# A change to a kernel

A Trainium2 kernel in Tile. Each change is traced through the code before it is run; then its result is given, and at the end why.

## The inputs

From the reference program:

~~~python
D_MODEL = 2048
BATCH = 1
SEQ = 256
DEPTH = 1
PLE_DIM = 256
BLK = 128
EPS = 1e-6
A_HEAD_DIM = 128
A_WIDTH = D_MODEL // 2
A_HEADS = A_WIDTH // A_HEAD_DIM
A_BRANCHES = ((128, 1), (512, 4), (2048, 16))
B_HEAD_DIM = 64
B_WIDTH = D_MODEL - A_WIDTH
B_HEADS = B_WIDTH // B_HEAD_DIM
B_GROUP = 8
B_KV_HEADS = B_HEADS // B_GROUP
B_WINDOW = 128
MIX_WIDTH = A_WIDTH + B_WIDTH
IN_COLS = 3 * A_WIDTH + B_WIDTH + 2 * B_KV_HEADS * B_HEAD_DIM
N_GROUPS = 4
EXPERTS_PER_GROUP = 8
N_EXPERTS = N_GROUPS * EXPERTS_PER_GROUP
TOP_K = 2
D_EXPERT = D_MODEL // 8
kernel_name = "hymba_dilated_sinkswa_hiermoe_ple"
_drawn_inputs = setup_inputs
def setup_inputs(seed: int = 0) -> dict:
    key = jax.random.key(seed)
    ks = jax.random.split(key, 20)
    def nrm(k, shape, scale):
        return jax.random.normal(k, shape, jnp.float32) * scale
    return {
        "x": nrm(ks[0], (BATCH, SEQ, D_MODEL), 1.0),
        "p": nrm(ks[1], (DEPTH, BATCH, SEQ, PLE_DIM), 1.0),
        "w_in": nrm(ks[2], (DEPTH, D_MODEL, IN_COLS), D_MODEL ** -0.5),
        "w_out": nrm(ks[3], (DEPTH, MIX_WIDTH, D_MODEL), MIX_WIDTH ** -0.5),
        "sinks": nrm(ks[4], (DEPTH, B_HEADS), 1.0),
        "g_mix": 1.0 + nrm(ks[5], (DEPTH, D_MODEL), 0.02),
        "g_moe": 1.0 + nrm(ks[6], (DEPTH, D_MODEL), 0.02),
        "g_ple": 1.0 + nrm(ks[7], (DEPTH, D_MODEL), 0.02),
        "g_final": 1.0 + nrm(ks[8], (D_MODEL,), 0.02),
        "w_grp": nrm(ks[9], (DEPTH, D_MODEL, N_GROUPS), D_MODEL ** -0.5),
        "b_grp": nrm(ks[10], (DEPTH, N_GROUPS), 0.01),
        "w_exp": nrm(ks[11], (DEPTH, D_MODEL, N_GROUPS, EXPERTS_PER_GROUP), D_MODEL ** -0.5),
        "b_exp": nrm(ks[12], (DEPTH, N_GROUPS, EXPERTS_PER_GROUP), 0.01),
        "w_gate": nrm(ks[13], (DEPTH, N_EXPERTS, D_MODEL, D_EXPERT), D_MODEL ** -0.5),
        "w_up": nrm(ks[14], (DEPTH, N_EXPERTS, D_MODEL, D_EXPERT), D_MODEL ** -0.5),
        "w_down": nrm(ks[15], (DEPTH, N_EXPERTS, D_EXPERT, D_MODEL), D_EXPERT ** -0.5),
        "w_ple": nrm(ks[16], (DEPTH, PLE_DIM, D_MODEL), PLE_DIM ** -0.5),
        "w_ple_gate": nrm(ks[17], (DEPTH, D_MODEL, D_MODEL), D_MODEL ** -0.5),
    }
def setup_inputs(seed=0):
    import zlib
    import numpy as np
    out = dict(_drawn_inputs(seed))
    spreads = {}
    factors = {'g_ple': 39.959, 'g_final': 8.194, 'b_grp': 5.384, 'b_exp': 4.703}
    for name, (base, spread) in spreads.items():
        noise = np.random.default_rng([zlib.crc32(name.encode()), seed]).standard_normal(out[name].shape)
        drawn = base * np.exp(spread * noise) if base else spread * noise
        out[name] = __import__('jax').numpy.asarray(drawn.astype(out[name].dtype))
    for name, factor in factors.items():
        out[name] = (out[name] * factor).astype(out[name].dtype)
    return out
~~~

## The kernel

This version passes the check below. Parts that the changes do not touch are left out, as marked.

~~~python
import math
import numpy as np
import concourse.bass as bass
import concourse.tile as tile
from concourse import bacc, bass_utils, mybir
from concourse._compat import with_exitstack
from concourse.masks import make_identity
F32 = mybir.dt.float32
F32R = mybir.dt.float32r
BF16 = mybir.dt.bfloat16
I32 = mybir.dt.int32
U32 = mybir.dt.uint32
# ... lines 13 to 15 left out
PSUM = bass.MemoryType.PSUM
P = 128
S = 256
D = 2048
NT = 2
NC = D // P
# ... lines 22 to 24 left out
BP = BH // 2
NG = 4
EPG = 8
NE = NG * EPG
GW = 8
NL = GW + NE
DE = 256
CAP = 32
PLE = 256
EPS = 1e-6
BIG = 1.0e30
RUSH = ((0, 0, 0, 0, 0), (20, 20, 40, 20, 20))
CUT = (2, 4, 7, 8)
LAST = (1, 1)
# ... lines 39 to 56 stand in the diff
        self.nc, self.slots, self.turn = nc, [], 0
    def grow(self, pool, n):
        self.slots += [[self.turn + 0.5, pool] for _ in range(n)]
    def tile(self, shape, name, dtype=F32, keep=False):
        self.turn += 1
        slot = min(self.slots, key=lambda s: s[0])
        slot[0] = math.inf if keep else self.turn
        self.last = slot
        return slot[1].tile(shape, dtype, name=name, tag="w")
    def load(self, view, shape, name, keep=False):
        w = self.tile(shape, name, keep=keep)
        self.nc.sync.dma_start(w, view)
        return w
    def free(self, slots):
        for slot in slots:
            slot[0] = self.turn + 0.5
@with_exitstack
def layer(ctx, tc, T, out):
# ... lines 75 to 82 stand in the diff
    eps = const.tile([P, 1], F32, name="eps")
    iota0 = const.tile([P, NE], F32, name="iota0")
    iota1 = const.tile([P, NE], F32, name="iota1")
    ones_b = const.tile([P, P], BF16, name="ones_b")
    triu_b = const.tile([P, P], BF16, name="triu_b")
    gmoe = const.tile([P, NC], F32, name="gmoe")
    gmoe_r = const.tile([P, NC], F32, name="gmoe_r")
    wcomb = const.tile([P, NT, NE], F32, name="wcomb")
    rank = const.tile([P, NT, NE], F32, name="rank")
    rstd1 = const.tile([P, NT], F32, name="rstd1")
    cnt_i = const.tile([P, 1], I32, name="cnt_i")
# ... lines 94 to 98 left out
    ring1 = ctx.enter_context(tc.tile_pool(name="ring1", bufs=8))
    ring = Ring(nc)
    ring.grow(ring1, 8)
    mixed = Ring(nc)
    mixed.grow(ctx.enter_context(tc.tile_pool(name="mixed", bufs=4, reuse_waits="tile")), 4)
    mix_hi, mix_lo = zip(*[[mixed.tile([P, NC // 2, S], "mixed", F32R) for _ in range(2)] for _ in range(2)][::-1])
    pool_mix = tc.tile_pool(name="mix", bufs=1, reuse_waits="tile")
    mix = pool_mix.__enter__()
    gmix = mix.tile([P, NC], F32, name="gmix")
    sink = mix.tile([P, BH], F32, name="sink")
    nsink = mix.tile([P, BH], F32, name="nsink")
    wr = mix.tile([P, NC * NL + 96 - NL], F32, name="wr")
    wr_v = wr[:, 0 : NC * NL].rearrange("p (b c n) -> p b c n", b=4, c=4)
    def rows4(v):
        return v.rearrange("(b p c) -> p b c", b=4, c=4)
# ... lines 114 to 120 stand in the diff
        for t in range(NT):
# ... lines 122 to 128 stand in the diff
    G.dma_start(brt[:, 0:NG], T["b_grp"].to_broadcast([P, NG]))
    G.dma_start(brt[:, GW:NL], T["b_exp"].rearrange("o g e -> o (g e)").to_broadcast([P, NE]))
    V.memset(eps, EPS)
    V.memset(brt[:, NG:GW], -BIG)
    def router_setup():
        G.memset(wr[:, NC * NL :], 0.0)
        G.memset(wr_v[:, :, :, NG:GW], 0.0)
        for b in range(4):
            rows = slice(b * 512, (b + 1) * 512)
            nc.sync.dma_start(wr_v[:, b, :, 0:NG], T["w_grp"][0][rows].rearrange("(p c) g -> p c g", c=4))
            nc.sync.dma_start(wr_v[:, b, :, GW:NL], T["w_exp"][0][rows].rearrange("(p c) g e -> p c (g e)", c=4))
        triu = qkv.tile([P, P], F32, name="triu", tag="bias", bufs=4)
        G.memset(triu, 1.0)
        G.affine_select(triu, triu, [[1, P]], ALU.is_ge, 0.0, base=0, channel_multiplier=-1)
        G.iota(iota0, [[1, NE]], base=0, channel_multiplier=0, allow_small_or_imprecise_dtypes=True)
        G.iota(iota1, [[1, NE]], base=1, channel_multiplier=0, allow_small_or_imprecise_dtypes=True)
# ... lines 145 to 190 left out
            tp = ps_at.tile([P, 2, S], F32, name="tp", tag="S", bufs=2)
# ... lines 192 to 212 left out
        A.activation(rstd0, rstd0, AF.Sqrt, bias=eps, scale=1.0 / D)
        V.reciprocal(rstd0, rstd0)
    def input_factor_rows():
        tp = ps_at.tile([P, 2, S], F32, name="tp", tag="S", bufs=2)
# ... lines 217 to 228 left out
    def chunk(ps, c, whl, n, token_major):
        wh, wl = whl
        if token_major:
            for t in range(NT):
                o = ps[:, t * n : (t + 1) * n]
# ... lines 234 to 237 left out
                PE.matmul(o, xl, wh[:, :n], start=False, stop=(c == NC - 1), skip_group_check=True)
        else:
            for f in range(n // P):
                o = ps[:, f * S : (f + 1) * S]
                fh = wh[:, f * P : (f + 1) * P]
                fl = wl[:, f * P : (f + 1) * P]
                PE.matmul(o, fh, xn_hi[:, c, :], start=(c == 0 and f % 2 == 0), stop=False, skip_group_check=True)
                PE.matmul(o, fh, xn_lo[:, c, :], start=False, stop=False, skip_group_check=True)
                PE.matmul(o, fl, xn_hi[:, c, :], start=False, stop=(c == NC - 1), skip_group_check=True)
# ... lines 247 to 253 stand in the diff
        nb = 512 // n
        ws = list(ws)
        ahead = list(ahead)
        for b0 in range(0, 4, nb):
            w = ws.pop(0) if ws else load_columns(col, n, b0, nb)
            for k in range(4 * nb):
                whl = ahead.pop(0) if ahead else split_w(w[:, k // 4, k % 4, :], n)
                chunk(ps, 4 * b0 + k, whl, n, token_major)
        return ps
    def scaled(dst, ps, scale, first=0):
        n, m = dst.shape[1:]
        V.scalar_tensor_tensor(
            dst, ps, scale, rb[:, first : first + m].unsqueeze(1).to_broadcast([P, n, m]), ALU.mult, ALU.mult
# ... lines 267 to 284 left out
    with tc.manual_schedule():
        ps = ps_mm.tile([P, 1024], F32, name="ps", tag="mm")
# ... lines 287 to 289 left out
        for _ in range(START[0]):
# ... lines 291 to 293 left out
        for _ in range(START[1]):
            PE.matmul(idle[:, 0:P], ones, ones, start=True, stop=True)
        ahead = [cut(n) for n in range(3)]
# ... lines 297 to 312 left out
    ps = projection(KB, 256, False, kv_w, ahead)
    kf = qkv.tile([P, S], F32, name="kf", tag="bias", bufs=4)
    V.tensor_tensor(kf, ps[:, 0:S], rb, ALU.mult)
    for g in range(2):
        gs = slice(64 * g, 64 * g + 64)
        for i in range(2):
            rows = slice(64 * i, 64 * i + 64)
            A.activation(k_hi[rows, g, :], kf[gs], AF.Copy)
            V.tensor_copy(kpad[rows, g, i, :], kf[gs, 0:P])
        for i in range(2):
            rows = slice(64 * i, 64 * i + 64)
# ... lines 324 to 326 left out
    tp = ps_at.tile([P, 2, S], F32, name="tp", tag="S", bufs=2)
# ... lines 328 to 349 left out
        tp = ps_at.tile([P, 512], F32, name="tpp", tag="T")
# ... lines 351 to 408 left out
    for half in range(2):
# ... lines 410 to 412 left out
        pairs = iter(range(BP) if half == 0 else ())
        for _, j in zip(range(3), pairs):
            pair_b(j)
        proj_fm(QA + 512 * half, qa, -(128.0 ** -0.5))
        for _, j in zip(range(3), pairs):
            pair_b(j)
        proj_fm(KA + 512 * half, ka, 1.0)
        for j in pairs:
            pair_b(j)
        ps = projection(VA + 512 * half, 512, True)
        for t in range(NT):
            A.activation(va[:, t, :], ps[:, t * 512 : (t + 1) * 512], AF.Copy, scale=rstd0[:, t : t + 1])
        for i in range(4):
            head_a(4 * half + i, qa, ka, va, i)
        if half == 0:
            with tc.manual_schedule():
                router_setup()
    pool_xn.__exit__(None, None, None)
    ring.grow(ctx.enter_context(tc.tile_pool(name="ring2", bufs=4, side="right", reuse_waits="tile")), 4)
    pool_qkv.__exit__(None, None, None)
    ring.grow(ctx.enter_context(tc.tile_pool(name="ring3", bufs=6, side="right", reuse_waits="tile")), 6)
# ... lines 434 to 447 stand in the diff
                for t in range(NT):
                    o = ps[:, t * 512 : (t + 1) * 512]
                    mh, ml = (m[kc // 8][:, kc % 8, t * P : (t + 1) * P] for m in (mix_hi, mix_lo))
# ... lines 451 to 453 left out
    def out_rows(cb):
        ps = outs[cb]
        for t in range(NT):
            hb = h[:, t, cb * 512 : (cb + 1) * 512]
            V.tensor_tensor(hb, ps[:, t * 512 : (t + 1) * 512], hb, ALU.add)
            hb_v = hb.rearrange("p (q c) -> p c q", c=4)
            tp = ps_at.tile([P, 4, P], F32, name="tp", tag="S", bufs=2)
# ... lines 461 to 474 left out
    for cb in range(2):
# ... lines 476 to 492 left out
    ha = ctx.enter_context(tc.tile_pool(name="hacc", bufs=1, reuse_waits="tile"))
    hid_all = ha.tile([P, NE // 4, 2, P], F32, name="hid_all")
    acc = [ha.tile([P, NT, 512], F32, name="acc0")]
    pool_exs = tc.tile_pool(name="exs", bufs=1, reuse_waits="tile")
    exs = pool_exs.__enter__()
    pool_ex = tc.tile_pool(name="ex", bufs=1, reuse_waits="tile")
    exq = pool_ex.__enter__()
    ss = const.tile([P, NT], F32, name="ss")
    V.tensor_reduce(ss, ss4, AX.X, ALU.add)
    A.activation(rstd1, ss, AF.Sqrt, bias=eps, scale=1.0 / D)
# ... lines 503 to 518 left out
    psk = ctx.enter_context(tc.tile_pool(name="ps_ks", bufs=1, space=PSUM, reuse_waits="tile"))
# ... lines 520 to 523 left out
        for _ in range(n):
# ... lines 525 to 557 left out
    def weights():
        V.tensor_scalar(ngm, gmax[:, :, 0], -1.0, None, ALU.mult)
        for t in both:
            A.activation(ohg[:, t, :], L[:, t, 0:NG], AF.Exp, bias=ngm[:, t : t + 1], accum_out=pg[:, t : t + 1])
        V.reciprocal(pg, pg)
        V.tensor_tensor(ex, emax[:, :, 1], emax[:, :, 0], ALU.subtract)
        A.activation(ex, ex, AF.Exp)
        V.tensor_scalar(w1, ex, 1.0, None, ALU.add)
        V.reciprocal(w1, w1)
        V.tensor_tensor(w1, w1, pg, ALU.mult)
        V.tensor_tensor(w2, w1, ex, ALU.mult)
        for t in both:
            V.tensor_scalar(wcomb[:, t, :], eq[:, t, 1, :], w2[:, t : t + 1], None, ALU.mult)
            V.scalar_tensor_tensor(wcomb[:, t, :], eq[:, t, 0, :], w1[:, t : t + 1], wcomb[:, t, :], ALU.mult, ALU.add)
        PE.matmul(cu[:, 2 * NE : 3 * NE], ones_b, M[:, 0, :], start=False, stop=False, skip_group_check=True)
        PE.matmul(cu[:, 2 * NE : 3 * NE], ones_b, M[:, 1, :], start=False, stop=True, skip_group_check=True)
        V.tensor_reduce(cmax, cu[:, 2 * NE : 3 * NE], AX.X, ALU.max)
        V.tensor_copy(cnt_i, cmax)
    gple = brt[:, 0:NC]
    w_gate = T["w_gate"][0]
    w_up = T["w_up"][0]
    w_down = T["w_down"][0]
    h_v = h.rearrange("p t (q c) -> p t c q", c=NC)
    io4 = iota1.unsqueeze(1).to_broadcast([P, 4, CAP])
    n_groups = NE // 4
    def spread(v, t, g):
        return v[:, t, 4 * g : 4 * g + 4].unsqueeze(2).to_broadcast([P, 4, CAP])
    def take(steps, n):
        for _ in zip(range(n), steps):
            pass
    def gather_rows(g):
        gr = exq.tile([P, NT, P], F32, name="gr", tag="gr")
        for t in range(NT):
            V.tensor_tensor(gr[:, t, :].rearrange("p (e r) -> p e r", e=4), spread(rank, t, g), io4, ALU.is_equal)
            V.tensor_scalar(gr[:, t, :], gr[:, t, :], rstd1[:, t : t + 1], None, ALU.mult)
        return gr
    def gather(g, xg):
        gr = gather_rows(g)
        for c in range(0, NC, 4):
            px = pse.tile([P, 4, P], F32, name="px", tag="px")
            for k in range(4):
# ... lines 599 to 604 stand in the diff
        def part(b):
            ps = pse.tile([P, 512], F32, name="px0", tag="px")
            for t in range(NT):
                PE.matmul(ps, gr[:, t, :], h[:, t, 512 * b : 512 * b + 512], start=(t == 0), stop=(t == 1))
            held[b] = acc[0][:, b % 2, :]
            if b % 2:
                V.tensor_copy(held[b], ps)
            else:
                A.copy(held[b], ps)
        def turn(b):
            rows_v = held[b].rearrange("p (q c) -> p c q", c=4)
            tp = psk.tile([P, 4, P], F32, name="px1", tag="sc", bufs=2)
            for c in range(4):
                PE.transpose(tp[:, c, :], rows_v[:, c, :], ident)
            gv = gmoe_r[:, 4 * b : 4 * b + 4]
            V.tensor_tensor(xg[:, 4 * b : 4 * b + 4, :], tp, gv.unsqueeze(2).to_broadcast([P, 4, P]), ALU.mult)
        return part, turn
    def load_half(g, k, i):
        parts = []
        name, v = (("wg", w_gate), ("wu", w_up))[k]
        for q in range(4):
            e = 4 * g + q
            if (g, k, i, q) == (0, 1, 1, 3):
                w = hid_all.rearrange("p g c r -> p (g c r)").rearrange("p (c f) -> p c f", f=DE)
            else:
                w = ring.tile([P, NC // 2, DE], name)
            if g:
                nc.sync.dma_start(w, v[e].rearrange("(p c) f -> p c f", c=NC)[:, 8 * i : 8 * i + 8, :])
            else:
                nc.sync.dma_start(
                    w.rearrange("p (b c) f -> p b c f", b=2),
                    v[e].rearrange("(b p c) f -> p b c f", b=4, c=4)[:, 2 * i : 2 * i + 2],
# ... lines 637 to 665 stand in the diff
            gv = gw[:, t, :].rearrange("p (e r) -> p e r", e=4)
            V.tensor_tensor(gv, spread(rank, t, g), io4, ALU.is_equal)
            V.tensor_tensor(gv, gv, spread(wcomb, t, g), ALU.mult)
        tp = psk.tile([P, 512], F32, name="tpw", tag="tp")
        for t in range(NT):
# ... lines 671 to 698 stand in the diff
        V.tensor_tensor(wov, wov, wcomb, ALU.mult)
        for t in range(NT):
            mt = exq.tile([P, NC, P], F32, name="mt", tag="xg")
            for c in range(NC):
                px = pse.tile([P, P], F32, name="pxm", tag="px")
                sc = exs.tile([P, P], F32, name="scm", tag="gw")
                V.tensor_scalar(sc, h_v[:, t, c, :], rstd1[:, t : t + 1], None, ALU.mult)
                PE.transpose(px, sc, ident)
                V.tensor_scalar(mt[:, c, :], px, gmoe[:, c : c + 1], None, ALU.mult)
            with tc.For_i(0, NE, 1) as i:
                we = w1[:, 0:1]
                V.tensor_copy(we, wov[:, t, bass.ds(i, 1)])
                gu = pse.tile([P, 2, DE], F32, name="guf", tag="gu")
                for c in range(0, NC, 2):
                    for k, src in enumerate((w_gate, w_up)):
# ... lines 714 to 726 left out
                for j in range(8):
                    wd = exs.tile([P, 2, DE], F32, name="wdf", tag="y")
                    nc.sync.dma_start(wd, w_down[bass.ds(i, 1)].rearrange("o (p c) d -> p (o c) d", c=2)[:, :, DE * j : DE * j + DE])
                    sc = psk.tile([P, 512], F32, name="scf", tag="sc", bufs=2)
                    for c in range(2):
                        PE.matmul(sc[:, 0:DE], hft[:, c, :], wd[:, c, :], start=(c == 0), stop=(c == 1))
                    hb = acc[j // 2][:, t, DE * (j % 2) : DE * (j % 2) + DE]
                    V.tensor_tensor(hb, hb, sc[:, 0:DE], ALU.add)
    def embedding():
        extra = ring.tile([P, D], "late", keep=True)
        slots = [ring.last]
        pin = extra[:, 0 : D - 512].rearrange("p (t d) -> p t d", t=NT)[:, :, 0:PLE]
        pt = extra[:, D - 512 :].rearrange("p (c t) -> p c t", c=2)
        v = T["w_ple"][0].rearrange("(q c) n -> q c n", c=2)
        nc.sync.dma_start(pin, T["p"][0, 0].rearrange("(t q) d -> q t d", q=P))
        wple = []
        for c in range(2):
            wple.append(ring.load(v[:, c, :], [P, D], "wple", keep=True))
            slots.append(ring.last)
        pin_v = pin.rearrange("p t (q c) -> p t c q", c=2)
        px = psk.tile([P, 2, S], F32, name="pxp", tag="sc", bufs=2)
        for c in range(2):
            for t in range(NT):
                PE.transpose(px[:, c, t * P : (t + 1) * P], pin_v[:, t, c, :], ident)
        A.copy(pt, px)
        for n in range(8):
            t, j = n % 2, n // 2
            sc = psk.tile([P, 512], F32, name="scp", tag="sc", bufs=2)
            for c in range(2):
                PE.matmul(sc, pt[:, c, t * P : (t + 1) * P], wple[c][:, 512 * j : 512 * j + 512], start=(c == 0), stop=(c == 1))
            A.copy(emb[j // 2][:, t, 512 * (j % 2) : 512 * (j % 2) + 512], sc)
            if n == 7:
                ring.free(slots)
            yield
    def load_gain():
        for (base, n), first in zip(BLOCKS, CHUNK):
# ... lines 763 to 814 stand in the diff
    fin = ctx.enter_context(tc.tile_pool(name="fin", bufs=1, reuse_waits="tile"))
    split = ctx.enter_context(tc.tile_pool(name="split2", bufs=3, reuse_waits="tile"))
    psf = ctx.enter_context(tc.tile_pool(name="ps_fin", bufs=2, space=PSUM, reuse_waits="tile"))
    n_hi, n_lo = ([ring.tile([P, NC // 2, S], name, F32R, True) for _ in range(2)] for name in ("n_hi", "n_lo"))
    z = h
    ss4 = fin.tile([P, NT, 4], F32, name="ss4f")
    ss5 = fin.tile([P, NT, len(BLOCKS)], F32, name="ss5")
    rstd2 = fin.tile([P, NT], F32, name="rstd2")
    def block(b):
        base, n = BLOCKS[b]
        return acc[base // 512][:, :, base % 512 : base % 512 + n]
    def operand(b):
        chunks = BLOCKS[b][1] // P
        a_v = block(b).rearrange("p t (q c) -> p t c q", c=chunks)
        for c in range(0, chunks, 2):
            tp = psk.tile([P, 2, S], F32, name="tpn", tag=("tp", "sc")[c // 2], bufs=1 + c // 2)
            for k in range(2):
                for t in range(NT):
                    PE.transpose(tp[:, k, t * P : (t + 1) * P], a_v[:, t, c + k, :], ident)
            for k in range(2):
                n = CHUNK[b] + c + k
                A.activation(n_hi[n // 8][:, n % 8, :], tp[:, k, :], AF.Copy, scale=gple[:, n : n + 1])
            for k in range(2):
                n = CHUNK[b] + c + k
                V.scalar_tensor_tensor(
                    n_lo[n // 8][:, n % 8, :], tp[:, k, :], gple[:, n : n + 1], n_hi[n // 8][:, n % 8, :].bitcast(F32), ALU.mult, ALU.subtract
                )
            yield
    def squares(b):
        for t in range(NT):
# ... lines 845 to 856 stand in the diff
        PE.matmul(o, nh, whl[0], start=start, stop=False, skip_group_check=True)
        PE.matmul(o, nh, whl[1], start=False, stop=False, skip_group_check=True)
        PE.matmul(o, nl, whl[0], start=False, stop=stop, skip_group_check=True)
# ... lines 860 to 868 stand in the diff
                        if n == 3:
                            ring.free([slot])
                        yield whl
    def last_cuts(ws):
        w_hi, w_lo = ([ring.tile([P, 4, 512], name, F32R, True) for _ in range(2)] for name in ("w_hi", "w_lo"))
        for n in range(8):
            wv = ws[n // 4][:, n % 2, 512 * (n // 2 % 2) : 512 * (n // 2 % 2) + 512]
            hi, lo = w_hi[n // 4][:, n % 4, :], w_lo[n // 4][:, n % 4, :]
            A.activation(hi, wv, AF.Copy)
            (G if n in CUT_G else V).tensor_tensor(lo, wv, hi.bitcast(F32), ALU.subtract)
            yield hi, lo
    class Ahead:
        def __init__(self, pieces, n):
            self.pieces, self.n, self.ready = pieces, n, []
        def look(self, n):
            while len(self.ready) < n:
                p = next(self.pieces, None)
                if p is None:
                    break
                self.ready.append(p)
        def next(self):
# ... lines 890 to 913 stand in the diff
                                V.tensor_tensor(zb, pv, zb, ALU.add)
                        yield
    def factor(dst, ss):
        V.tensor_reduce(dst, ss, AX.X, ALU.add)
        V.tensor_scalar(dst, dst, 1.0 / D, EPS, ALU.mult, ALU.add)
        G.tensor_tensor(dst, dst, mhalf, ALU.pow)
    def finish(t, cb, ps):
        i = 4 * t + cb
        sg = sgs[:, 512 * (i % 4) : 512 * (i % 4) + 512]
        eb = emb[cb // 2][:, t, 512 * (cb % 2) : 512 * (cb % 2) + 512]
        a = acc[cb][:, t, :]
        E = V if i in ON_V else G
        with tc.high_priority(RUSH[t][0]):
            A.activation(sg, ps, AF.Sigmoid, scale=rstd2[:, t : t + 1])
# ... lines 928 to 937 left out
        for cb in range(4):
# ... lines 939 to 943 left out
    def last_operand(t, tp):
# ... lines 945 to 948 left out
        for k in range(2):
            n = CHUNK[4] + k
            A.activation(n_hi[n // 8][:, n % 8, ts], tp[:, t, k, :], AF.Copy, scale=gple[:, n : n + 1])
        for k in range(2):
            n = CHUNK[4] + k
            V.scalar_tensor_tensor(
                n_lo[n // 8][:, n % 8, ts], tp[:, t, k, :], gple[:, n : n + 1], n_hi[n // 8][:, n % 8, ts].bitcast(F32), ALU.mult, ALU.subtract
            )
        jk = split.tile([P, 512], F32, name="jk", tag="wl")
        A.activation(jk[:, : BLOCKS[4][1]], block(4)[:, t, :], AF.Square, accum_out=ss5[:, t, 4:5])
        factor(rstd2[:, t : t + 1], ss5[:, t, :])
    def bank(t, cb, tag):
        ps = psk.tile([P, 512], F32, name="ps", tag=tag, bufs=2 if tag == "sc" else 1)
        PE.matmul(ps, n_hi[0][0:1, 0, 0:P], n_hi[0][0:1, 0:2, :].rearrange("p c t -> p (c t)"), start=True, stop=True)
        A.copy(ps, z[:, t, cols(cb)])
        return ps
    A.activation(rstd2[:, 0:1], eps, AF.Sigmoid)
# ... lines 966 to 987 stand in the diff
        ab = block(b)
        for t in range(0, NT, 512 // n):
            sc = psk.tile([P, 512], F32, name="sc", tag="sc", bufs=2)
            for i in range(512 // n):
                o = sc[:, n * i : n * i + n]
                rows = slice((t + i) * P, (t + i + 1) * P)
                for j, g in enumerate(gs):
                    for k in range(2):
                        PE.matmul(
                            o, held[:, g, rows], y[:, k, n * j : n * j + n],
                            start=(j + k == 0), stop=(j == len(gs) - 1 and k == 1), skip_group_check=True,
                        )
            a = ab[:, t : t + 512 // n, :]
            V.tensor_tensor(a, a, sc.rearrange("p (t n) -> p t n", n=n), ALU.add)
# ... lines 1002 to 1010 stand in the diff
                if final:
                    w_last = [load_gate(b, 0, i)[0] for i in range(W4)]
                    last = Ahead(last_cuts(w_last), 0)
                wd = load_rows(gs, b)
                turn += 1
                y = yy[:, turn % 2]
                if final:
                    w_last += [load_gate(b, 0, i)[0] for i in range(W4, 2)]
                    gfin = ring.tile([P, D], "gfin", keep=True)
                    nc.sync.dma_start(gfin, T["g_final"].unsqueeze(0).to_broadcast([P, D]))
# ... lines 1021 to 1041 stand in the diff
    last_operand(0, tp)
    banks[1, 2] = bank(1, 2, "sc")
    last.look(CUT[3])
    for t in range(NT):
        for cb in range(4):
            if t == 0:
                last.look(min(8, 2 * cb + LOOK))
# ... lines 1049 to 1051 left out
                banks[1, 3] = bank(1, 3, "tp")
            ps = held_ps[cb][:, t, :] if cb < 2 else banks[t, cb]
            for k in range(2):
                gate_part(ps, t, 14 + k, last.ready[2 * cb + k], False, k == 1)
# ... lines 1056 to 1070 stand in the diff
        layer(tc, T, out[0])
    r = bass_utils.run_bass_kernel_spmd(nc, [arrays], core_ids=[0])
    return r.results[0]["out_0_dram"]
~~~

## The check

Each version is built for the chip and then run in the instruction-level simulator with its race detector on. The run must end, and the outputs must be finite and agree with the reference within bounds. A version can fail by a data race, a semaphore race, a deadlock, NaN or inf, wrong values, a read of memory that it has not written, or a refusal by the build. The simulator fills memory that was never written with NaN and refuses most reads of bytes that still belong to an earlier tile. Tile gives a tile its slot at its first write; tiles of one tag take their slots in the order in which the code first writes them, while other ready work may be reordered; a deadlock over slots is found when the kernel is built.

## Change 1, to the kernel above

~~~diff
--- before.py
+++ after.py
@@ -39,18 +39,18 @@
 UNITS = (((0, 1), (2, 3), (4, 5), (6, 7)), ((2, 3), (6, 7), (0, 1), (4, 5)))
 W4 = 1
 ON_V = (0, 1, 2, 3, 4)
-EMB = (2, 3)
+EMB = (4, 5)
 CUT_G = (0, 5, 6)
 LOOK = 2
 HURRY = 40
 SECOND = (0, 1)
 BLOCKS = ((0, 512), (512, 512), (1024, 512), (1536, 256), (1792, 256))
-EARLY = 2
+EARLY = 1
 CHUNK = [b // P for b, _ in BLOCKS]
-PLAN = (((0, 1), (0, 1)), ((2,), (0, 1)), ((3,), (1, 0)))
+PLAN = ((0, (0, 1)), (1, (0, 1)), (2, (0, 1)), (3, (1, 0)))
 WARM = (1, 1)
 START = (6, 8)
-PACE = ((2,) + (4,) * 7, (2, 4, 4, 4), (4, 3, 1, 0))
+PACE = ((0,) + (2,) * 7, (0,) + (2,) * 7, (2, 4, 4, 4), (4, 3, 1, 0))
 QA, KA, VA, QB, KB = 0, 1024, 2048, 3072, 4096
 class Ring:
     def __init__(self, nc):
@@ -75,8 +75,6 @@
     nc = tc.nc
     V, A, G, PE = nc.vector, nc.scalar, nc.gpsimd, nc.tensor
     x = T["x"][0]
-    w_in = T["w_in"][0]
-    w_out = T["w_out"][0]
     const = ctx.enter_context(tc.tile_pool(name="const", bufs=1))
     ident = const.tile([P, P], F32, name="ident")
     ones = const.tile([P, P], F32, name="ones")
@@ -114,7 +112,9 @@
     make_identity(nc, ident)
     G.memset(ones, 1.0)
     A.dma_start(gmix.rearrange("p (b c) -> p b c", b=4), rows4(T["g_mix"][0]))
-    w_in_v = w_in.rearrange("(b p c) n -> p b c n", b=4, c=4)
+    w_in, w_kv = T["w_in"], T["w_kv"]
+    def rows_of(tile):
+        return tile.rearrange("p c n -> p (c n)")
     first = [ring.tile([P, 4, 512], "w") for _ in range(4)]
     def load_x(b):
         cs = slice(b * 512, (b + 1) * 512)
@@ -122,7 +122,7 @@
             nc.sync.dma_start(h[:, t, cs], x[t * P : (t + 1) * P, cs])
     for b in range(4):
         load_x(b)
-        nc.sync.dma_start(first[b], w_in_v[:, b, :, QB : QB + 512])
+        nc.sync.dma_start(rows_of(first[b]), w_in[QB // 512, b])
     G.dma_start(sink, T["sinks"].to_broadcast([P, BH]))
     G.dma_start(gmoe, T["g_moe"][0].rearrange("(p c) -> p c", c=NC))
     G.dma_start(gmoe_r.rearrange("p (b c) -> p b c", b=4), rows4(T["g_moe"][0]))
@@ -247,7 +247,7 @@
     def load_columns(col, n, b0, nb):
         w = ring.tile([P, nb, 4, n], "w")
         for b in range(nb):
-            nc.sync.dma_start(w[:, b], w_in_v[:, b0 + b, :, col : col + n])
+            nc.sync.dma_start(rows_of(w[:, b]), w_in[col // 512, b0 + b] if n == 512 else w_kv[b0 + b])
         return w
     def projection(col, n, token_major, ws=(), ahead=()):
         ps = ps_mm.tile([P, 1024], F32, name="ps", tag="mm")
@@ -434,14 +434,13 @@
     lg = ps_at.tile([P, 512], F32, name="lg", tag="O")
     work = tc.tile_pool(name="work", bufs=1, reuse_waits="tile")
     wk = work.__enter__()
-    w_out_v = w_out.rearrange("(k p) n -> p k n", p=P)
     outs = {}
     def out_part(cb, k0):
         if k0 == 8:
             outs[cb] = ps_mm.tile([P, 1024], F32, name="ps", tag="mm")
         ps = outs[cb]
         for k1 in (k0, k0 + 4):
-            w = ring.load(w_out_v[:, k1 : k1 + 4, cb * 512 : (cb + 1) * 512], [P, 4, 512], "w")
+            w = ring.load(T["w_out"][cb, k1 // 4], [P, 4 * 512], "w").rearrange("p (k n) -> p k n", k=4)
             for k in range(4):
                 kc = k1 + k
                 wh, wl = split_w(w[:, k, :], 512)
@@ -599,6 +598,7 @@
                 for t in range(NT):
                     PE.matmul(px[:, k, :], h_v[:, t, c + k, :], gr[:, t, :], start=(k == 0 and t == 0), stop=(t == 1), skip_group_check=True)
             V.tensor_tensor(xg[:, c : c + 4, :], px, gmoe[:, c : c + 4].unsqueeze(2).to_broadcast([P, 4, P]), ALU.mult)
+            yield
     def first_rows(xg):
         gr = gather_rows(0)
         held = {}
@@ -637,29 +637,25 @@
                 )
             parts.append(w)
         return parts
-    def load_experts(g, order):
-        return {(k, i): load_half(g, k, i) for k, i in order}
-    def hidden(g, xg, ws, between=lambda k, i: None):
+    def hidden(g, xg, ws, order):
         gu = pse.tile([P, 2, DE], F32, name="gu", tag="gu")
-        for n, (k, i) in enumerate(ws):
+        for n, (k, i) in enumerate(order):
             for c in range(8):
                 for q in range(4):
                     PE.matmul(
                         gu[32 * q : 32 * q + 32, k, :], xg[:, 8 * i + c, 32 * q : 32 * q + 32], ws[k, i][q][:, c, :],
                         start=(n == 0 and c == 0), stop=(n == 3 and c == 7), skip_group_check=True,
                     )
-            between(k, i)
-        hs = exq.tile([P, DE], F32, name="hs", tag="hs")
-        A.activation(hs, gu[:, 0, :], AF.Silu)
-        V.tensor_tensor(hs, gu[:, 1, :], hs, ALU.mult)
+            if n == 3:
+                hs = exq.tile([P, DE], F32, name="hs", tag="hs")
+                A.activation(hs, gu[:, 0, :], AF.Silu)
+                V.tensor_tensor(hs, gu[:, 1, :], hs, ALU.mult)
+            yield
         gt = psk.tile([P, 2, P], F32, name="gt", tag="tp")
         for c in range(2):
             PE.transpose(gt[:, c, :], hs.rearrange("p (q c) -> p c q", c=2)[:, c, :], ident)
         A.copy(hid_all[:, g], gt)
-    def load_down(g):
-        v = w_down[4 * g : 4 * g + 4].rearrange("e (p c) d -> c p e d", c=2)
-        ws = [[ring.load(v[c, :, 2 * i : 2 * i + 2, 0:1024], [P, 2, 1024], "wd") for i in range(2)] for c in range(2)]
-        return [[ws[c][q // 2][:, q % 2, :] for q in range(4)] for c in range(2)]
+        yield
     def places(g):
         gw = exs.tile([P, NT, P], F32, name="gw", tag="gw")
         for t in range(NT):
@@ -671,28 +667,36 @@
             PE.transpose(tp[:, t * P : (t + 1) * P], gw[:, t, :], ident)
         V.tensor_reduce(wrow[:, g : g + 1], tp[:, 0:S], AX.X, ALU.add)
         V.tensor_scalar(held[:, g, :], tp[:, 0:S], 0.0, None, ALU.is_gt)
-    def products(dn, g, wd, cs):
+    def products(dn, g, wd, q0=0):
         for c in range(2):
             for q in range(4):
                 PE.matmul(
-                    dn[32 * q : 32 * q + 32, :], hid_all[:, g, c, 32 * q : 32 * q + 32], wd[c][q][:, cs],
+                    dn[32 * q : 32 * q + 32, :], hid_all[:, g, c, 32 * q : 32 * q + 32], wd[c][:, q0 + q, :],
                     start=(c == 0), stop=(c == 1),
                 )
     def weighted(g, dn, y):
         w = wrow[:, g : g + 1]
         A.activation(y[:, 0], dn, AF.Copy, scale=w)
         V.scalar_tensor_tensor(y[:, 1], dn, w, y[:, 0].bitcast(F32), ALU.mult, ALU.subtract)
-    def down(g, b, wd):
-        dn = psk.tile([P, 512], F32, name="dn", tag=("dn", "tp")[b])
-        products(dn, g, wd, slice(512 * b, 512 * b + 512))
-        y = yy[:, b]
+    def load_rows(gs, b):
+        v = T[f"w_down{b}"]
+        return [
+            ring.load(v[gs[0] // len(gs), c], [P, 2048], "wd").rearrange("p (e n) -> p e n", e=4 * len(gs))
+            for c in range(2)
+        ]
+    def down(g, wd):
+        dn = psk.tile([P, 512], F32, name="dn", tag="dn")
+        products(dn, g, wd)
+        y = yy[:, g % 2]
         weighted(g, dn, y)
+        yield
         for t in range(NT):
             sc = psk.tile([P, 512], F32, name="sc", tag="sc", bufs=2)
             for j in range(2):
                 PE.matmul(sc, held[:, g, t * P : (t + 1) * P], y[:, j], start=(j == 0), stop=(j == 1))
-            a = acc[b][:, t, :]
-            V.tensor_tensor(a, h[:, t, 512 * b : 512 * b + 512] if g == 0 else a, sc, ALU.add)
+            a = acc[0][:, t, :]
+            V.tensor_tensor(a, h[:, t, 0:512] if g == 0 else a, sc, ALU.add)
+        yield
     def overflow():
         wov = hid_all[:, n_groups - 1, 0, 0 : NT * NE].rearrange("p (t e) -> p t e", t=NT)
         V.tensor_scalar(wov, rank, float(CAP), None, ALU.is_gt)
@@ -763,52 +767,76 @@
             c = n // P
             G.dma_start(gple[:, first : first + c], T["g_ple"][0][base : base + n].rearrange("(p c) -> p c", c=c))
     wrow = brt[:, NC : NC + n_groups]
-    xg = exq.tile([P, NC, P], F32, name="xg", tag="xg")
-    with tc.manual_schedule(engines={mybir.EngineType.PE, mybir.EngineType.DVE, mybir.EngineType.Activation}):
-        ws = load_experts(0, ((0, 0), (1, 0), (0, 1), (1, 1)))
-        wd = load_down(0)
+    halves = ((0, 0), (0, 1), (1, 0), (1, 1))
+    engines = {mybir.EngineType.PE, mybir.EngineType.DVE, mybir.EngineType.Activation, mybir.EngineType.Pool}
+    with tc.manual_schedule(engines=engines):
+        order = ((0, 0), (1, 0), (0, 1), (1, 1))
+        ws = {o: load_half(0, *o) for o in order}
+        wd = load_rows((0,), 0)
+        xg = exq.tile([P, NC, P], F32, name="xg", tag="xg")
         part, turn = first_rows(xg)
         for b in range(2):
             part(b)
         for b in range(2):
             turn(b)
-        def rest_of_rows(k, i):
-            if (k, i) == (1, 0):
-                for b in range(2, 4):
-                    part(b)
-                for b in range(2, 4):
-                    turn(b)
-        hidden(0, xg, ws, rest_of_rows)
-    order = ((0, 0), (0, 1), (1, 0), (1, 1))
-    for g in range(n_groups):
-        if g in (0, n_groups - 1):
-            rest = ring.tile([P, 2, NT, 512], "acc", keep=True)
-            acc += [rest[:, b] for b in range(2 if g == 0 else 1)]
-        if g:
-            ws = load_experts(g, order)
-        else:
-            held = ring.tile([P, n_groups, S], "held", F32R, True)
-            yy = ring.tile([P, 2, 2, 512], "y", F32R, True)
-        if g == n_groups - 1:
-            for b in range(EARLY, 4):
-                G.tensor_copy(acc[b], h[:, :, 512 * b : 512 * b + 512])
-            worst = nc.values_load(cnt_i[0:1, 0:1], min_val=0, max_val=S)
-            with tc.If(worst > CAP):
-                overflow()
-        if g == EMB[0]:
-            emb = [ring.tile([P, NT, 1024], "emb", keep=True) for _ in range(2)]
-            blocks = embedding()
-            load_gain()
-        if g:
-            xg = exq.tile([P, NC, P], F32, name="xg", tag="xg")
-            gather(g, xg)
-            hidden(g, xg, ws, lambda k, i: next(blocks) if g in EMB else None)
-            wd = load_down(g)
-        else:
-            weights()
-        places(g)
-        for b in range(EARLY):
-            down(g, b, wd)
+        steps = hidden(0, xg, ws, order)
+        take(steps, 2)
+        for b in range(2, 4):
+            part(b)
+        for b in range(2, 4):
+            turn(b)
+        weights()
+        ahead = {o: load_half(1, *o) for o in halves[:2]}
+        held = ring.tile([P, n_groups, S], "held", F32R, True)
+        yy = ring.tile([P, 2, 2, 512], "y", F32R, True)
+        xgs = [xg, ring.tile([P, NC, P], "xg", keep=True)]
+        take(steps, 1)
+        for g in range(n_groups):
+            if g + 1 < n_groups:
+                rows = gather(g + 1, xgs[(g + 1) % 2])
+            if g == 0:
+                places(g)
+                take(steps, 1)
+                take(rows, 2)
+            else:
+                if g == n_groups - 1:
+                    rest = [ring.tile([P, 2, NT, 512], "acc", keep=True) for _ in range(2)]
+                    acc += [rest[b // 2][:, b % 2] for b in range(3)]
+                ws = dict(ahead)
+                for o in halves:
+                    if o not in ws:
+                        ws[o] = load_half(g, *o)
+                ahead = {}
+                if g == n_groups - 1:
+                    take(adds, 1)
+                    for b in range(1, 4):
+                        G.tensor_copy(acc[b], h[:, :, 512 * b : 512 * b + 512])
+                    worst = nc.values_load(cnt_i[0:1, 0:1], min_val=0, max_val=S)
+                    with tc.If(worst > CAP):
+                        overflow()
+                if g == EMB[0]:
+                    emb = [ring.tile([P, NT, 1024], "emb", keep=True) for _ in range(2)]
+                    blocks = embedding()
+                    load_gain()
+                wd = load_rows((g,), 0)
+                steps = hidden(g, xgs[g % 2], ws, halves)
+                for n in range(4):
+                    if n == 3:
+                        places(g)
+                    take(steps, 1)
+                    if n == 0 and g < n_groups - 1:
+                        take(adds, 1)
+                    if g + 1 < n_groups:
+                        take(rows, 1)
+                    if g in EMB:
+                        take(blocks, 1)
+            take(steps, 1)
+            adds = down(g, wd)
+            take(adds, 1)
+            if g == 0:
+                take(rows, 2)
+        ring.free([s for s in ring.slots if s[0] == math.inf][2:3])
+        take(adds, 1)
     pool_pe.__exit__(None, None, None)
     pool_ex.__exit__(None, None, None)
     pool_exs.__exit__(None, None, None)
@@ -845,12 +873,8 @@
             jk = split.tile([P, 512], F32, name="jk", tag="wl")
             A.activation(jk[:, : BLOCKS[b][1]], block(b)[:, t, :], AF.Square, accum_out=ss5[:, t, b : b + 1])
     def load_gate(b, k, half):
-        base, n = BLOCKS[b]
-        rows = T["w_ple_gate"][0][base : base + n].rearrange("(q c) n -> q c n", c=n // P)
-        return ring.load(rows[:, k : k + 2, 1024 * half : 1024 * half + 1024], [P, 2, 1024], "wpg", True), ring.last
-    def pairs(bs):
-        ks = [(b, k) for b in bs for k in range(0, BLOCKS[b][1] // P, 2)]
-        return [(b, k, (b, k) == ks[0], (b, k) == ks[-1]) for b, k in ks]
+        w = ring.load(T["w_ple_gate"][(CHUNK[b] + k) // 2, half], [P, 2048], "wpg", True)
+        return w.rearrange("p (c n) -> p c n", c=2), ring.last
     def gate_part(o, t, n, whl, start, stop):
         nh = n_hi[n // 8][:, n % 8, t * P : (t + 1) * P]
         nl = n_lo[n // 8][:, n % 8, t * P : (t + 1) * P]
@@ -860,9 +884,9 @@
     def cols(cb):
         return slice(cb * 512, (cb + 1) * 512)
     def cuts():
-        for bs, halves in PLAN:
+        for b, halves in PLAN:
             for half in halves:
-                for b, k, _, _ in pairs(bs):
+                for k in range(0, BLOCKS[b][1] // P, 2):
                     w, slot = load_gate(b, k, half)
                     for n in range(4):
                         whl = split_w(w[:, n % 2, 512 * (n // 2) : 512 * (n // 2) + 512], 512)
@@ -890,24 +914,24 @@
             self.look(self.n + 1)
             return self.ready.pop(0)
     def gate(pieces):
-        for bs, halves in PLAN:
+        for b, halves in PLAN:
+            chunks = BLOCKS[b][1] // P
             for half in halves:
                 ps = [None, None]
-                for b, k, first, last in pairs(bs):
+                for k in range(0, chunks, 2):
                     for n in range(4):
-                        i, c, cb = n // 2, n % 2, 2 * half + n // 2
-                        if first and c == 0:
+                        i, c, cb = n // 2, k + n % 2, 2 * half + n // 2
+                        if c == 0:
                             ps[i] = psf.tile([P, 1024], F32, name="ps", tag="mm")
                         whl = pieces.next()
                         for t in range(NT):
-                            o = ps[i][:, t * 512 : (t + 1) * 512]
-                            gate_part(o, t, CHUNK[b] + k + c, whl, first and c == 0, last and c == 1)
-                        if last and c == 1:
+                            gate_part(ps[i][:, t * 512 : (t + 1) * 512], t, CHUNK[b] + c, whl, c == 0, c == chunks - 1)
+                        if c == chunks - 1:
                             zb = z[:, :, cols(cb)]
                             pv = ps[i].rearrange("p (t n) -> p t n", t=NT)
-                            if bs == PLAN[0][0]:
+                            if b == 0:
                                 A.copy(zb, pv)
-                            elif bs == PLAN[-1][0] and cb < 2:
+                            elif b == PLAN[-1][0] and cb < 2:
                                 held_ps[cb] = pv
                                 V.tensor_tensor(pv, pv, zb, ALU.add)
                             else:
@@ -966,22 +990,17 @@
     mhalf = brt[:, NC + n_groups : NC + n_groups + 1]
     G.memset(mhalf, -0.5)
     held_ps = {}
-    def load_rows(gs, b):
-        base, n = BLOCKS[b]
-        v = w_down[4 * gs[0] : 4 * gs[-1] + 4].rearrange("e (p c) d -> c p e d", c=2)
-        return [ring.load(v[c, :, :, base : base + n], [P, 4 * len(gs), n], "wd") for c in range(2)]
     def down_rows(gs, b, wd, tags, y):
         n = BLOCKS[b][1]
-        for j, g in enumerate(gs):
+        parts = [(j, g, slice(n * j, n * j + n)) for j, g in enumerate(gs)]
+        for j, g, part in parts:
             if j < len(tags):
                 dn = psk.tile([P, 512], F32, name="dn", tag=tags[j], bufs=1 + (tags[j] == "sc"))
-            part = slice(n * j, n * j + n)
-            products(dn[:, part], g, [[w[:, 4 * j + q, :] for q in range(4)] for w in wd], slice(0, n))
+            products(dn[:, part], g, wd, 4 * j)
             if len(tags) > 1:
                 weighted(g, dn[:, part], y[:, :, part])
         if len(tags) == 1:
-            for j, g in enumerate(gs):
-                part = slice(n * j, n * j + n)
+            for _, g, part in parts:
                 weighted(g, dn[:, part], y[:, :, part])
     def add_rows(gs, b, y):
         n = BLOCKS[b][1]
@@ -1002,9 +1021,9 @@
     with tc.manual_schedule():
         pieces = Ahead(cuts(), 2)
         steps = gate(pieces)
-        turn = 0
+        turn, late = 0, None
         for b in range(EARLY, len(BLOCKS)):
-            ops = [operand(i) for i in (range(EARLY) if b == EARLY else (b - 1,))]
+            op = operand(b - 1)
             units = [(g,) for g in range(n_groups)] if b < 3 else UNITS[b - 3]
             for u, gs in enumerate(units):
                 final = b == 4 and u == len(units) - 1
@@ -1021,21 +1040,23 @@
                     sgs = ring.tile([P, D], "sg", keep=True)
                     last.look(CUT[0])
                     take(steps, 99)
+                    add_rows(*late)
                     banks = {(0, 2): bank(0, 2, "dn")}
                     last.look(CUT[1])
                     down_rows(gs, b, wd, ("tp", "sc"), y)
                     add_rows(gs, b, y)
                     break
                 down_rows(gs, b, wd, (("tp", "dn")[(len(units) - 1 - u) % 2],), y)
+                if late:
+                    add_rows(*late)
+                late = (gs, b, y)
                 if u == 0:
-                    for op in ops:
-                        for _ in range(2):
-                            take(op, 1)
-                            take(steps, b > EARLY)
+                    for _ in range(2):
+                        take(op, 1)
+                        take(steps, b > EARLY)
                 take(steps, PACE[b - EARLY][u])
-                if u in (1, 2) and u <= len(ops):
-                    squares(b - 1 if len(ops) == 1 else u - 1)
-                add_rows(gs, b, y)
+                if u == 1:
+                    squares(b - 1)
     last.look(CUT[2])
     tp = psk.tile([P, NT, 2, P], F32, name="tpn", tag="tp")
     banks[0, 3] = bank(0, 3, "sc")
@@ -1056,15 +1077,34 @@
             finish(t, cb, ps)
         norm_rows(t)
 NAMES = (
-    "x", "p", "w_in", "w_out", "sinks", "g_mix", "g_moe", "g_ple", "g_final", "w_grp", "b_grp",
-    "w_exp", "b_exp", "w_gate", "w_up", "w_down", "w_ple", "w_ple_gate",
+    "x", "p", "sinks", "g_mix", "g_moe", "g_ple", "g_final", "w_grp", "b_grp", "w_exp", "b_exp", "w_gate", "w_up",
+    "w_down", "w_ple",
 )
+def layouts(inputs):
+    w = inputs["w_in"][0]
+    v = {"w_in": w[:, 0:KB].reshape(4, P, 4, KB // 512, 512).transpose(3, 0, 1, 2, 4).reshape(KB // 512, 4, P, 2048)}
+    v["w_kv"] = w[:, KB:].reshape(4, P, 4 * 256)
+    v["w_out"] = inputs["w_out"][0].reshape(4, 4, P, 4, 512).transpose(3, 0, 2, 1, 4).reshape(4, 4, P, 2048)
+    w = inputs["w_ple_gate"][0]
+    pairs = []
+    for base, n in BLOCKS:
+        rows = w[base : base + n].reshape(P, n // 256, 2, 2, 1024).transpose(1, 3, 0, 2, 4)
+        pairs.append(rows.reshape(n // 256, 2, P, 2048))
+    v["w_ple_gate"] = np.concatenate(pairs)
+    w = inputs["w_down"][0]
+    for i, (base, n) in enumerate(BLOCKS):
+        e = 2048 // n
+        rows = w[:, :, base : base + n].reshape(NE // e, e, P, 2, n).transpose(0, 3, 2, 1, 4)
+        v[f"w_down{i}"] = rows.reshape(NE // e, 2, P, 2048)
+    return v
 def kernel(**inputs):
-    arrays = {f"in_{n}_dram": np.ascontiguousarray(inputs[n]) for n in NAMES}
+    inputs = {n: np.asarray(a) for n, a in inputs.items()}
+    named = {n: inputs[n] for n in NAMES} | layouts(inputs)
+    arrays = {f"in_{n}_dram": np.ascontiguousarray(a) for n, a in named.items()}
     nc = bacc.Bacc("TRN2", target_bir_lowering=False, num_devices=1, dynamic_dma_scratch_size=2048)
     T = {
         n: nc.dram_tensor(f"in_{n}_dram", arrays[f"in_{n}_dram"].shape, F32, kind="ExternalInput").ap()
-        for n in NAMES
+        for n in named
     }
     out = nc.dram_tensor("out_0_dram", (1, S, D), F32, kind="ExternalOutput").ap()
     with tile.TileContext(nc) as tc:
~~~

### Trace

1. The diff, in order.
 - Constants: `EMB=(4,5)`, `EARLY=1`, four-entry `PLAN` and `PACE`.
 - Weights: `w_in`, `w_kv`, `w_out`, `w_ple_gate` and `w_down0..4` arrive in new DRAM layouts, so every matching DMA source changes.
 - `gather`, `hidden` and `down` become generators. `load_rows` replaces `load_down`, and `products` takes `q0`.
 - The expert loop becomes one manual schedule that includes Pool. It has two `xg` buffers (exq tag "xg" and a kept ring slot), `ahead` loads for group 1, and both `rest` tiles taken at g=7.
 - One kept slot is freed after the loop.
 - Gate phase: `cuts` and `gate` run per block, and `add_rows` is delayed through `late`.
 - Host: `layouts`, `named`.

2. Are the input-projection layouts right? `w[:,0:4096].reshape(4,P,4,8,512).transpose(3,0,1,2,4)` gives [8,4,P,4,512]. Entry [6,b] holds columns 3072..3583 of rows (b p c), which is the old `w_in_v[:, b, :, QB:QB+512]`. `w_kv` is 2048x256 reshaped to (4,128,1024), and `w_kv[b]` matches `rows_of(w[:, b])`, [P,1024]. The `kv_w` load is left out.

3. `w_out`: row = 512a+128k+p, so reshape(4,4,P,4,512) and transpose(3,0,2,1,4) yield [cb,a,p,k,512]. `T["w_out"][cb, k1 // 4]` is the old slice.

4. `w_ple_gate`: row q*(n/128)+2*pair+c gives [pair,half,q,c,1024]. The pair counts are 2,2,2,1,1. `(CHUNK[b]+k)//2` with CHUNK 0,4,8,12,14 gives 0,1 / 2,3 / 4,5 / 6 / 7. It agrees.

5. `w_down`: e=4 for n=512 and e=8 for n=256. The shape is [32/e,2,P,e,n]. With gs=(6,7), `gs[0]//len(gs)` is 3, experts 24..31, and `q0=4*j` picks group 7 at j=1. Rows 2p+c match `hs.rearrange("p (q c) -> p c q", c=2)`. The full `w_down` stays in NAMES for `overflow`.

6. Does every generator run to its end? `zip(range(n), steps)` asks `range` first, so nothing extra is pulled. For group 0, `hidden` takes 2 steps, then 1, then 1 in the g=0 branch, and the shared `take(steps, 1)` runs the `gt` transposes. For g>=1 it is four takes plus one. `gather` has four yields: 2+2 at g=0 and one per n later. `embedding` has eight: four at g=4 and four at g=5, so `ring.free(slots)` runs inside the eighth. `down(0)` adds at g=1, n=0; `down(6)` adds before `overflow`; `down(7)` after the loop. All are complete.

7. The two `xg` buffers: `hidden(g)` reads `xgs[g%2]` while `gather(g+1)` writes the other. At g=1, rows for group 2 go into `xgs[0]`, last read by `hidden(0)`, earlier in PE order. `mt` takes tag "xg" at g=7, when `xgs[0]` was last read by `hidden(6)`. Tile orders the rest.

8. First writes. `first_rows` parks rows in `acc[0]`. The four turns read them before `down(0)` writes `acc[0]` from `h` plus `sc`. `rest` gives `acc[1..3]` as `rest[0][:,0]`, `rest[0][:,1]`, `rest[1][:,0]`, each [P,2,512] and each filled by `G.tensor_copy` before `overflow` reads it. `wov` uses `hid_all[:,7]`, not yet written with group 7. The weight view in `hid_all` is read by the last `hidden(0)` matmuls before `A.copy(hid_all[:, 0], gt)`.

9. PSUM. "tp" alternates `tpw` and `gt`, each evacuated before the next; "dn" is read by `weighted`; "sc" has two buffers. `y` alternates through `yy[:, g % 2]`. An accumulation's start clears bits in bank and quadrant, not data; `products` starts its own 32-partition quadrant per q, matching the quadrant zero region the Trainium skill's PSUM page describes. No group is opened over another one.

10. Slots at group 0. Loads take 15+2, then eight for `ahead`, then `held`, `yy`, `xg`. The last of the eight `ahead` loads need slots of group-0 tiles read in the first steps, which PE reaches without needing group 1. `held` is first written in `places(0)`, after three of the four `hidden(0)` steps. No cycle there.

11. Slots at g=7. Kept: `held`, `yy`, `xg`, two `emb`, two `rest`: seven. The printed grows give 18 slots, leaving 11 for sixteen expert loads that the code writes before `tc.If`. Could a load wait on a matmul behind the If? Load 12 reuses load 1's place, read only by `hidden(7)`. The earlier version kept six of the same 18 and also had sixteen loads in front of the If, so it too had loads waiting. SP is not in `engines`, so those loads may be placed after the If unit.

12. A sharper form: `rest` is first written after those loads in the same tag. If one of its pools also holds a reused load, `G.tensor_copy(acc[3], ...)` would wait for `hidden(7)`, behind the If. The earlier `rest` at g=7 stood in the same relation with one tile instead of two. Whether the ring also receives the four "mixed" slots lies in lines left out, and so does the exact rotation. The new version needs one slot more than before at this point, a real pressure increase that the printed lines neither close nor turn into a definite cycle.

13. `ring.free([...][2:3])` picks by list position, not by age. Entries only count room in a pool, so it matters only that the pool equals that of `xg`, whose last reader `hidden(7)` is past. With the printed rotation, `xg` and the third infinite entry both fall in `ring1`; hidden allocations could shift this.

14. Gate phase. Steps: 16+16+16+8=56. Block 1 takes 14; block 2 takes 2+14=30 total; block 3 takes 2+2+12=46; block 4 takes 2+4+3+1=56. Step 17 would need operand 1: it comes after u=0 of block 2, where `take(op, 1)` ran. Step 33 needs operand 2, produced at u=0 of block 3. Step 49 needs operand 3, and u=0 of block 4 supplies it first.

15. `late`: at u=0 of block b, `add_rows(*late)` finishes block b-1 before `operand(b-1)` reads it. `yy` has two halves and `late` is consumed before `turn` returns to its half. The final unit adds `late` too. `squares` covers 0..3 at u=1, and block 4's squares come from `last_operand`.

16. Forecast: arithmetic, layouts and step counts all close. The riskiest new access is the second `rest` tile at g=7, first written by `G.tensor_copy` behind sixteen loads. The nearest line that closes it is `engines`, which leaves SP free to issue loads later. A slot deadlock remains the main alternative, and a pass is the likelier result.

Verdict before the run: it passes the check (chance of passing: 62 in 100).

### Result

The version deadlocked.

~~~text
DeadlockException: Deadlock detected!
Tile acc_5799 (needed by I-5842, InstTensorCopy from kernel.py::813) is waiting for a slot of tag 'w' of pool 'ring1' (bufs=8); all of that tag's slots are held by held_4147, wg_5800, wg_5802, wg_5804, wg_5806, wu_5830, xg_4149, y_4148.
Tile wd_6485 (needed by I-6486, InstDMACopy from kernel.py::68) is waiting for a slot of tag 'w' of pool 'ring3' (bufs=6); all of that tag's slots are held by acc_5798, wg_5814, wu_5816, wu_5822, wu_5824, wu_5828.
If the tiles on a line above must be live at the same time, raise bufs= for their tag or give some of them another tag.
  line 1110, in kernel: with tile.TileContext(nc) as tc:
~~~

## Trying a fix

Step 12 found it: acc_5799 is `rest[1]`, first written by I-5842 (line 813) after sixteen loads. `wu_5830` took its place in `ring1`; release needs `hidden(7)`, behind the If. `wd_6485` waits likewise. A repair must write `rest` first and keep reused loads behind the If.

~~~diff
--- before.py
+++ after.py
@@ -803,6 +803,8 @@
                     rest = [ring.tile([P, 2, NT, 512], "acc", keep=True) for _ in range(2)]
                     acc += [rest[b // 2][:, b % 2] for b in range(3)]
+                    for b in range(1, 4):
+                        G.tensor_copy(acc[b], h[:, :, 512 * b : 512 * b + 512])
                 ws = dict(ahead)
-                for o in halves:
+                for o in halves[:3]:
                     if o not in ws:
                         ws[o] = load_half(g, *o)
@@ -810,9 +812,8 @@
                 if g == n_groups - 1:
                     take(adds, 1)
-                    for b in range(1, 4):
-                        G.tensor_copy(acc[b], h[:, :, 512 * b : 512 * b + 512])
                     worst = nc.values_load(cnt_i[0:1, 0:1], min_val=0, max_val=S)
                     with tc.If(worst > CAP):
                         overflow()
+                ws[halves[3]] = load_half(g, *halves[3])
                 if g == EMB[0]:
                     emb = [ring.tile([P, NT, 1024], "emb", keep=True) for _ in range(2)]
~~~

Both `rest` tiles now get slots before the group 7 loads, from tiles that group 6 or earlier work releases. The four `(1, 1)` loads follow the If, so `wu_5830` may wait for the first step of `hidden(7)`. The order of `ring.tile` calls is unchanged, so the rotation does not shift. The main risk is a fault in the gate phase; left-out lines also limit certainty. Chance of passing: 70 in 100.

The patched version passed the check.

The run confirms that the build no longer deadlocks and the check passes; the patched version was not run on a chip. It cures the fault for the check and adds more order than needed: "A repair must" is too strong, since deferring the four `(1, 1)` loads likely suffices, counting left-out slots. The issue of `wu_5830` before the If is given up. `emb[1]` is also first written after later loads, and the build accepts it.

## Why change 1 failed

The rule that decides the case is Tile's: a slot is given at the first write, and first writes within a tag keep code order, so asking for `rest` early reserves nothing. Before the change six ring tiles were kept at this point; if the ring holds 22 slots, likely the 18 printed and four of "mixed", sixteen loads fitted exactly. The kept `xg` took that last place.

On a chip. The build stops while the instructions are being ordered, so no program exists and nothing reaches a chip.

The trace in hindsight. Step 12 described the failing shape, then left it open. Step 11 misjudged the earlier kernel, which it says "also had sixteen loads in front of the If, so it too had loads waiting": with likely 22 slots and six tiles kept, none had to wrap. Its 11 free slots were likely too few, 15 fitting the message, so load 16 and not load 12 wraps; but its own count also showed an overrun. Step 16 closed the risk with `engines`, which "leaves SP free to issue loads later". That cannot help, because first writes of a tag keep code order and the loads stand before `G.tensor_copy`. The last sentence of step 11 makes the same error for `wu_5830`. The patched version changes that order for `rest`. Comparing the order of requests with the order of first writes would have shown that a wrapped load can take a kept tile's place.

To carry over. When a change keeps one more tile in a shared ring, count kept tiles plus the loads written before a kept tile's first write against the slots, using write order and not `tile()` order. A load that wraps can take the kept tile's slot while its own release lies behind work that waits for the kept tile's first write, here through the If.
